# A change to a kernel

A Trainium2 kernel in raw Bass. Each change is traced through the code before it is run; then its result is given, and at the end why.

## The inputs

From the reference program:

~~~python
D_MODEL = 1024
BATCH = 1
SEQ = 1024
DEPTH = 2
CHUNK = 64
Q_BLOCK = 128
F32 = jnp.float32
HEAD_DIM = 64
N_HEADS_SB = 8
N_HEADS_FOX = 8
FORGET_BIAS = 3.0
N_HEADS_DSA = 16
DSA_LATENT = 192
DSA_ROPE = 64
DSA_KEY_DIM = DSA_ROPE + DSA_LATENT
DSA_V_HEAD = 64
IDX_HEADS = 16
IDX_DIM = 64
IDX_TOPK = 256
IDX_SCALE = (IDX_HEADS * IDX_DIM) ** -0.5
ROPE_THETA = 500000.0
D_FF = 2816
CONV_WIDTH = 3
LN_EPS = 1e-5
ALPHA = (2 * DEPTH) ** 0.25
BETA = (8 * DEPTH) ** -0.25
W_IN_AB = 3 * (N_HEADS_SB + N_HEADS_FOX) * HEAD_DIM + N_HEADS_FOX
W_IN_C = N_HEADS_DSA * DSA_KEY_DIM + DSA_ROPE + DSA_LATENT + IDX_HEADS * IDX_DIM + IDX_DIM + IDX_HEADS
kernel_name = 'hybrid_stickbreak_fox_dsa_convffn'
_drawn_inputs = setup_inputs
def setup_inputs(seed: int = 0) -> dict:
    key = jax.random.key(seed)
    ks = jax.random.split(key, 32)
    nrm = lambda k, shape, scale: jax.random.normal(k, shape, F32) * scale
    offsets = jax.random.randint(ks[1], (BATCH, 1), 0, 4096, dtype=jnp.int32)
    positions = (offsets + jnp.arange(SEQ, dtype=jnp.int32)[None, :]).astype(jnp.int32)
    inp = {'x': nrm(ks[0], (BATCH, SEQ, D_MODEL), 1.0), 'positions': positions}
    d_in = D_MODEL ** -0.5
    inp['l0_w_in'] = nrm(ks[2], (D_MODEL, W_IN_AB), d_in)
    inp['l0_b_f'] = FORGET_BIAS + nrm(ks[3], (N_HEADS_FOX,), 0.1)
    inp['l0_w_o'] = nrm(ks[4], (D_MODEL, D_MODEL), d_in * BETA)
    inp['l0_ln1_g'] = 1.0 + nrm(ks[5], (D_MODEL,), 0.02)
    inp['l0_ln1_b'] = nrm(ks[6], (D_MODEL,), 0.02)
    inp['l0_w_up'] = nrm(ks[7], (D_MODEL, 2 * D_FF), d_in)
    inp['l0_conv_w'] = nrm(ks[8], (CONV_WIDTH, D_FF), CONV_WIDTH ** -0.5)
    inp['l0_conv_b'] = nrm(ks[9], (D_FF,), 0.02)
    inp['l0_w_down'] = nrm(ks[10], (D_FF, D_MODEL), D_FF ** -0.5 * BETA)
    inp['l0_ln2_g'] = 1.0 + nrm(ks[11], (D_MODEL,), 0.02)
    inp['l0_ln2_b'] = nrm(ks[12], (D_MODEL,), 0.02)
    inp['l1_w_in'] = nrm(ks[13], (D_MODEL, W_IN_C), d_in)
    inp['l1_w_uv'] = nrm(ks[14], (N_HEADS_DSA, DSA_LATENT, DSA_V_HEAD), DSA_LATENT ** -0.5)
    inp['l1_w_o'] = nrm(ks[15], (N_HEADS_DSA * DSA_V_HEAD, D_MODEL), (N_HEADS_DSA * DSA_V_HEAD) ** -0.5 * BETA)
    inp['l1_ln1_g'] = 1.0 + nrm(ks[16], (D_MODEL,), 0.02)
    inp['l1_ln1_b'] = nrm(ks[17], (D_MODEL,), 0.02)
    inp['l1_w_up'] = nrm(ks[18], (D_MODEL, 2 * D_FF), d_in)
    inp['l1_conv_w'] = nrm(ks[19], (CONV_WIDTH, D_FF), CONV_WIDTH ** -0.5)
    inp['l1_conv_b'] = nrm(ks[20], (D_FF,), 0.02)
    inp['l1_w_down'] = nrm(ks[21], (D_FF, D_MODEL), D_FF ** -0.5 * BETA)
    inp['l1_ln2_g'] = 1.0 + nrm(ks[22], (D_MODEL,), 0.02)
    inp['l1_ln2_b'] = nrm(ks[23], (D_MODEL,), 0.02)
    return inp
def setup_inputs(seed=0):
    import zlib
    import numpy as np
    out = dict(_drawn_inputs(seed))
    spreads = {}
    factors = {'l0_b_f': 64.0,
     'l0_conv_b': 8.0,
     'l0_ln2_g': 2.688,
     'l1_ln1_g': 2.785,
     'l1_ln1_b': 2.782,
     'l1_conv_b': 8.0,
     'l1_ln2_g': 7.971,
     'l1_ln2_b': 8.211}
    for name, (base, spread) in spreads.items():
        noise = np.random.default_rng([zlib.crc32(name.encode()), seed]).standard_normal(out[name].shape)
        drawn = base * np.exp(spread * noise) if base else spread * noise
        out[name] = __import__('jax').numpy.asarray(drawn.astype(out[name].dtype))
    for name, factor in factors.items():
        out[name] = (out[name] * factor).astype(out[name].dtype)
    return out
~~~

## The kernel

This version passes the check below. Parts that the changes do not touch are left out, as marked.

~~~python
import numpy as np
from contextlib import ExitStack
import concourse.bass as bass
from concourse import mybir
F32 = mybir.dt.float32
BF16 = mybir.dt.bfloat16
I32 = mybir.dt.int32
ALU = mybir.AluOpType
ACT = mybir.ActivationFunctionType
AX = mybir.AxisListType
P = 128
D_MODEL = 1024
SEQ = 1024
DEPTH = 2
KT = D_MODEL // P
TB = SEQ // P
HALF = SEQ // 2
# ... lines 18 to 43 left out
BLOCKS = LATE_BLOCKS + EARLY_BLOCKS
# ... lines 45 to 73 left out
class Feed:
    def __init__(self, uses, used, dram, pieces, iters, counted=True):
# ... lines 76 to 78 left out
        for slot, _ in pieces:
# ... lines 80 to 93 left out
def program(nc, t_in, out):
    with ExitStack() as ctx:
# ... lines 96 to 109 left out
        def sem(name):
            return nc.alloc_semaphore(name)
# ... lines 112 to 137 left out
        def banks(b):
            return ps[:, b:b + 2, :].rearrange("p a n -> p (a n)")
# ... lines 140 to 181 left out
        def split_piece(pool, feed, n, i):
# ... lines 183 to 188 left out
            pool.tensor_tensor(w_lo[slot][:, 0:cols], w_stage[slot][:, 0:cols], w_hi[slot][:, 0:cols],
                               ALU.subtract).then_inc(w_split[slot], 1)
# ... lines 191 to 202 left out
        def products(pe, feed, n, i, bank, act_hi, act_lo, k0, k1, first, last):
            slot = feed.slot(n)
            pe.wait_ge(w_split[slot], feed.use(n, i) + 1)
            for k in range(k0, k1):
                wh = w_hi[slot][:, (k - k0) * P:(k - k0 + 1) * P]
                wl = w_lo[slot][:, (k - k0) * P:(k - k0 + 1) * P]
                for m, (w, a) in enumerate(((wh, act_hi), (wh, act_lo), (wl, act_hi))):
                    for h in range(2):
                        mm = pe.matmul(ps[:, bank + h, :], w, a[:, k, h * HALF:(h + 1) * HALF],
# ... lines 212 to 214 left out
        def row_product(pe, feed, n, bank, act_hi, act_lo, b, k, tiles):
            slot = feed.slot(n)
            rows = slice(b * P, (b + 1) * P)
            for m, (a, w) in enumerate(((act_hi, w_hi), (act_hi, w_lo), (act_lo, w_hi))):
                for h in range(2):
                    mm = pe.matmul(ps[:, bank + h, :], a[:, k, rows], w[slot][:, h * HALF:(h + 1) * HALF],
# ... lines 221 to 234 left out
        def product_part(pe, feed, n, h, ks):
            slot, bank = feed.slot(n), 2 * n
            for k in ks:
                wh, wl = w_hi[slot][:, k * P:(k + 1) * P], w_lo[slot][:, k * P:(k + 1) * P]
                for m, (w, a) in enumerate(((wh, xt_hi), (wh, xt_lo), (wl, xt_hi))):
                    mm = pe.matmul(ps[:, bank + h, :], w, a[:, k, h * HALF:(h + 1) * HALF],
# ... lines 241 to 244 left out
        def run_phases(*phases):
            with nc.Block() as block:
                @block.sync
                def _(sp):
# ... lines 249 to 251 left out
                def _(pool):
# ... lines 253 to 255 left out
                def _(pe):
# ... lines 257 to 259 left out
                def _(act):
# ... lines 261 to 263 left out
                def _(dve):
                    for p in phases:
                        p["vector"](dve)
        room = Room(arena)
# ... lines 268 to 300 left out
        def start_scalar(act):
# ... lines 302 to 305 left out
            for k in range(KT):
                act.wait_ge(s_xt[k], 16)
                act.activation(xt_hi[:, k, :], xt_f[:, k, :], ACT.Copy).then_inc(s_xh, 1)
# ... lines 309 to 311 left out
            act.activation(gate_x[:, :], banks(0)[0:8, :], ACT.Identity, bias=gate_b[:, 0:1]).then_inc(s_gact, 1)
# ... lines 313 to 318 left out
        def start_gpsimd(pool):
# ... lines 320 to 340 left out
            pool.tensor_tensor(wf_lo[:, :, :], wf_f[:, :, :], wf_hi[:, :, :], ALU.subtract).then_inc(s_wfl, 1)
# ... lines 342 to 344 left out
        def start_tensor(pe):
            pe.wait_ge(s_wfl, 1)
            for k in range(KT):
                pe.wait_ge(s_xl, k + 1)
                for h in range(2):
                    for m, (w, a) in enumerate(((wf_hi, xt_hi), (wf_hi, xt_lo), (wf_lo, xt_hi))):
                        mm = pe.matmul(ps[0:8, h, :], w[:, k, :], a[:, k, h * HALF:(h + 1) * HALF],
                                       start=(k == 0 and m == 0), stop=(k == KT - 1 and m == 2))
            mm.then_inc(s_gmm, 1)
        def start_vector(dve):
# ... lines 355 to 358 left out
            for k in range(KT):
                dve.wait_ge(s_xh, k + 1)
                dve.tensor_tensor(xt_lo[:, k, :], xt_f[:, k, :], xt_hi[:, k, :], ALU.subtract).then_inc(s_xl, 1)
# ... lines 362 to 370 left out
            gthen(dve.tensor_tensor_scan(gate_c[:, :], gate_m[:, :], gate_a[:, :], 0.0, ALU.add, ALU.subtract))
            for r in range(3):
                gthen(dve.tensor_copy(gate_p[:, :], gate_c[:, :]))
                gthen(dve.tensor_copy(cum_rows[32 * r:32 * r + 8, :], gate_p[:, :]))
                if r < 2:
                    gthen(dve.tensor_tensor(gate_c[:, :], gate_c[:, :], gate_p[:, :], ALU.subtract))
# ... lines 377 to 382 left out
        room = Room(arena)
# ... lines 384 to 413 left out
        def proj_half(pe, e, pair, units):
            n, bank = e // 2, proj_bank(e, pair)
            first = isinstance(pair, int) and pair == 0
            for u in units:
# ... lines 418 to 422 left out
                if e < 4:
                    h = e % 2
                    wh, wl = w_hi[n][:, u * P:(u + 1) * P], w_lo[n][:, u * P:(u + 1) * P]
                    for m, (w, a) in enumerate(((wh, xt_hi), (wh, xt_lo), (wl, xt_hi))):
                        mm = pe.matmul(ps[:, bank, :], w, a[:, u, h * HALF:(h + 1) * HALF],
# ... lines 428 to 448 left out
        def proj_dst(e, pair):
            if e < 4:
                hi, lo = ((nq_hi, nq_lo), (nk_hi, nk_lo))[e // 2]
                cols = slice(e % 2 * HALF, (e % 2 + 1) * HALF)
                return hi[:, cols], lo[:, cols], ps[:, proj_bank(e, pair), :]
# ... lines 454 to 456 left out
        def proj_evac_hi(act, e, pair):
            hi, _, src = proj_dst(e, pair)
# ... lines 459 to 464 left out
            act.activation(hi, src, ACT.Copy).then_inc(s_pjh, 1)
        def proj_evac_lo(dve, e, pair):
            hi, lo, src = proj_dst(e, pair)
            dve.wait_ge(s_pjh, 6 * pair + e + 1)
            dve.tensor_tensor(lo, src, hi, ALU.subtract).then_inc(s_pjl, 1)
# ... lines 470 to 499 left out
        class Turning:
            def __init__(self, tag, prob, pt_hi, pt_lo, group_done):
# ... lines 502 to 505 left out
                self.lo = sem(f"{tag}_turned_lo")
                assert BATCHES % 2 == 0
            def turn(self, pe, pair, t, weights, ready):
                pe.wait_ge(weights, ready)
                for n, j0, m in batch_list(t):
                    wait_if(pe, self.lo, BATCHES * pair + n - 1)
# ... lines 512 to 519 left out
            def write_hi(self, act, pair, t):
                for n, j0, m in batch_list(t):
                    hi, _, src = self.views(t, n, j0, m)
# ... lines 523 to 525 left out
                    act.activation(hi, src, ACT.Copy).then_inc(self.hi, 1)
            def write_lo(self, dve, pair, t):
                for n, j0, m in batch_list(t):
                    hi, lo, src = self.views(t, n, j0, m)
                    dve.wait_ge(self.hi, BATCHES * pair + n + 1)
                    dve.tensor_tensor(lo, src, hi, ALU.subtract).then_inc(self.lo, 1)
# ... lines 532 to 542 left out
        def pair_tensor(pe, pair, kind, prev, project):
            for slot in slots_of(kind, prev, 5):
# ... lines 545 to 567 left out
                for part, cuts in enumerate((((0, 3), (0, 1)), ((3, TB), (1, TB // 2)))):
# ... lines 569 to 575 left out
                    if part == 0:
                        pe.wait_ge(turning.lo, BATCHES * p + batches_through(4 * group + 3))
# ... lines 578 to 603 left out
        def pair_scalar(act, pair, kind, prev, project):
            if kind == "fox" and prev == "sb":
                act.preload_act_table_set("natural_log_exp_and_others")
            for slot in slots_of(kind, prev, 5):
# ... lines 608 to 614 left out
                if found:
                    p, group = found
                    _, _, rows, other = mix_views(group, p)
                    act.wait_ge(s_pv, 4 * p + group + 1)
                    act.activation(mix_t[rows, :], ps[other, 7, :], ACT.Copy).then_inc(s_ot, 1)
                found = group_in(slot, 5, pair, kind, prev)
                if found:
                    p, group = found
                    hi, _, rows, _ = mix_views(group, p)
                    act.wait_ge(s_os, 4 * p + group + 1)
                    act.activation(hi, ps[rows, 7, :], ACT.Copy).then_inc(s_oh, 1)
# ... lines 626 to 640 left out
                if kind == "sb":
                    scores = banks(2 * (t % 2))[:, 0:n]
# ... lines 643 to 649 left out
                if two_back == "fox":
                    w = prob[t2 % 4][:, 0:n2]
                    act.wait_ge(s_ri, STEPS * (p2 - N_SB // 2) + t2 + 1)
                    act.activation(w, w, ACT.Copy, scale=row_inv[:, t2 % 4:t2 % 4 + 1]).then_inc(s_wfox, 1)
                if kind == "fox":
                    act.wait_ge(s_nm, STEPS * (pair - N_SB // 2) + t + 1)
                    act.wait_ge(turning.made, turning.prob_free(pair, t))
                    act.activation(prob[t % 4][:, 0:n], banks(2 * (t % 2))[:, 0:n], ACT.Exp, scale=SB_SCALE,
                                   bias=neg_max[:, t % 4:t % 4 + 1],
                                   accum_out=row_sum[:, t % 4:t % 4 + 1]).then_inc(s_sfree, 1)
        def pair_vector(dve, pair, kind, prev, project):
            own = pair - N_SB // 2
            for slot in slots_of(kind, prev, 5):
# ... lines 663 to 665 left out
                if kind == "fox":
                    dve.wait_ge(s_qk, STEPS * pair + t + 1)
                    dve.tensor_reduce(row_max[:, t % 4:t % 4 + 1], banks(2 * (t % 2))[:, 0:n], AX.X,
# ... lines 669 to 676 left out
                if found:
                    p, group = found
                    _, _, rows, _ = mix_views(group, p)
# ... lines 680 to 682 left out
                if found:
                    p, group = found
                    hi, lo, rows, _ = mix_views(group, p)
                    dve.wait_ge(s_oh, 4 * p + group + 1)
                    dve.tensor_tensor(lo, ps[rows, 7, :], hi, ALU.subtract).then_inc(s_ol, 1)
# ... lines 688 to 703 left out
        def split_qkv_lo(pool, n, pair):
            pool.wait_ge(w_cast[n], feed_qkv.use(n, pair) + 1)
            pool.tensor_tensor(w_lo[n][:, :], w_stage[n][:, :], w_hi[n][:, :], ALU.subtract).then_inc(w_split[n], 1)
# ... lines 707 to 844 left out
        def back_and_norm(tag, feed, tiles, act_hi, act_lo, names, free_at, bank_of, next_feed, early, load_x=None,
# ... lines 846 to 977 left out
            def scalar_program(act):
                def deviation(i):
                    cell = ln_rstd[:, BLOCKS[i]:BLOCKS[i] + 1]
                    act.wait_ge(s_ve, TB * at + i + 1)
                    act.activation(cell, cell, ACT.Sqrt).then_inc(s_sd, 1)
                def highs(i):
                    act.wait_ge(s_nt, TB * at + i + 1)
                    b = BLOCKS[i]
                    for h, (hi, _, src) in enumerate(turned_views(i)):
                        act.activation(hi, src, ACT.Copy).then_inc(s_nh, 1)
                        if spill is not None:
                            act.activation(xt_f32[:, 4 * h:4 * h + 4, b * P:(b + 1) * P], src,
                                           ACT.Copy).then_inc(s_nf, 1)
# ... lines 991 to 1010 left out
            def vector_program(dve):
                def accumulate(i):
# ... lines 1013 to 1016 left out
                    dve.scalar_tensor_tensor(x_res[:, b, :], x_res[:, b, :], ALPHA, banks(bank_of[j]), ALU.mult,
                                             ALU.add).then_inc(s_acc, 1)
                    dve.wait_ge(s_acc, TB * at + i + 1)
                    for h in range(2):
                        dve.bn_stats(ln_stats[:, b, 6 * h:6 * h + 6],
                                     x_res[:, b, h * HALF:(h + 1) * HALF]).then_inc(s_st, 1)
# ... lines 1023 to 1026 left out
                def normalize(i):
# ... lines 1028 to 1030 left out
                    dve.scalar_tensor_tensor(x_res[:, b, :], x_res[:, b, :], ln_mv[:, b, 0:1], g_rows[:, :],
                                             ALU.subtract, ALU.mult).then_inc(s_g, 1)
# ... lines 1033 to 1038 left out
                def lows(i):
                    for h, (hi, lo, src) in enumerate(turned_views(i)):
# ... lines 1041 to 1043 left out
                        dve.tensor_tensor(lo, src, hi, ALU.subtract).then_inc(s_nl, 1)
# ... lines 1045 to 1080 left out
        sums_hi, sums_lo = [[side(f"token_sum_{n}{q}", [P, 4, HALF], BF16) for q in range(3)] for n in ("hi", "lo")]
        mixed_hi, mixed_lo, last_hi, last_lo = [[None, None] for _ in range(4)]
        for a in range(2):
            last_hi[a], last_lo[a] = [side(f"up_operand_{n}{a}", [P, HALF], BF16) for n in ("hi", "lo")]
        mixed_hi[0], mixed_lo[0] = [side(f"mixed_{n}0", [P, SEQ], BF16) for n in ("hi", "lo")]
        assert side.at <= res_at + 32 * KB
        x_spilled = [nc.dram_tensor(f"x_spilled{n}", (P, TB, D_MODEL), F32, kind="Internal").ap() for n in range(2)]
        room = Room(after_hid)
        conv = [room(f"conv{a}", [P, SEQ], F32) for a in range(2)]
        first_product = [room(f"first_product{a}", [P, HALF], F32) for a in range(2)]
        shared, early_part = [room(n, [P, HALF], F32) for n in ("shared_part", "early_part")]
        mixed_hi[1], mixed_lo[1] = [room(f"mixed_{n}1", [P, SEQ], BF16) for n in ("hi", "lo")]
# ... lines 1093 to 1102 left out
        def feed_forward_up(layer, feed, conv_rows, next_feed):
            gate_late, gate_early, up_early, up_late = 1, 0, 2, 3
            late, early = slice(HALF, SEQ), slice(0, HALF)
# ... lines 1106 to 1116 left out
            def gpsimd_program(pool):
                def lows_of(n):
# ... lines 1119 to 1121 left out
                    pool.tensor_tensor(w_lo[n][:, :], w_stage[n][:, :], w_hi[n][:, :], ALU.subtract).then_inc(w_split[n], 1)
                pool.wait_ge(s_ts, 4 * layer + 1)
                pool.tensor_tensor(xt_f32[:, lower, early], xt_f32[:, upper, early], xt_f32[:, lower, early],
                                   ALU.subtract).then_inc(s_ts, 1)
# ... lines 1126 to 1128 left out
                pool.tensor_tensor(xt_f32[:, upper, late], xt_f32[:, upper, late], xt_f32[:, upper, early],
                                   ALU.subtract).then_inc(s_ts, 1)
                for m in range(2 * PLAIN, FT):
# ... lines 1132 to 1134 left out
                    x, y = w_stage[lead][:, 0:HALF], w_stage[lead][:, HALF:SEQ]
                    z, w = w_stage[trail][:, 0:HALF], w_stage[trail][:, HALF:SEQ]
                    pool.wait_ge(w_loaded[lead], 16 * (feed.use(lead, i) + 1))
                    pool.wait_ge(s_wh, 2 * j + 1)
                    pool.tensor_tensor(w_lo[lead][:, :], w_stage[lead][:, :], w_hi[lead][:, :],
                                       ALU.subtract).then_inc(s_wlo, 1)
                    pool.wait_ge(w_loaded[trail], 16 * (feed.use(trail, i) + 1))
                    pool.wait_ge(s_wh, 2 * j + 2)
                    pool.tensor_tensor(last_lo[a][:, :], w, last_hi[a][:, :], ALU.subtract).then_inc(s_wlo, 1)
# ... lines 1144 to 1146 left out
                    pool.tensor_tensor(z, x, z, ALU.subtract).then_inc(s_ws, 1)
                    pool.wait_ge(s_ws, 4 * j + 2)
                    pool.tensor_tensor(x, w, x, ALU.subtract).then_inc(s_ws, 1)
                    pool.wait_ge(s_ws, 4 * j + 3)
                    pool.tensor_tensor(y, y, x, ALU.subtract).then_inc(s_ws, 1)
                    pool.wait_ge(s_ws, 4 * j + 4)
                    pool.wait_ge(w_cast[lead], feed.use(lead, i) + 1)
                    pool.tensor_tensor(mixed_lo[a][:, :], w_stage[lead][:, :], mixed_hi[a][:, :],
                                       ALU.subtract).then_inc(w_split[lead], 1)
                    pool.wait_ge(w_cast[trail], feed.use(trail, i) + 1)
                    pool.tensor_tensor(w_lo[trail][:, :], w_stage[trail][:, :], w_hi[trail][:, :],
                                       ALU.subtract).then_inc(w_split[trail], 1)
                split_first(pool, next_feed)
            def tensor_program(pe):
# ... lines 1161 to 1174 left out
                for m in range(2 * PLAIN, FT):
# ... lines 1176 to 1178 left out
                    left, right = slice(0, HALF), slice(HALF, SEQ)
# ... lines 1180 to 1207 left out
            def scalar_program(act):
                def token_hi(n, dst, ks, cols, order):
# ... lines 1210 to 1212 left out
                    act.activation(dst, xt_f32[:, ks, cols], ACT.Copy).then_inc(s_th, 1)
                def plain_hi(n):
                    act.wait_ge(w_loaded[n], 16 * (feed.use(n, 1) + 1))
                    act.wait_ge(w_used[n], feed.used(n, 1))
                    act.activation(w_hi[n][:, :], w_stage[n][:, :], ACT.Copy).then_inc(w_cast[n], 1)
# ... lines 1218 to 1220 left out
                def hidden_hi(m):
                    act.wait_ge(s_hm, pairs0 + m + 1)
                    act.activation(hid_hi[:, m, :], conv[m % 2][:, :], ACT.Copy).then_inc(s_hh, 1)
                def plain_operands(m):
# ... lines 1225 to 1229 left out
                    act.activation(w_hi[lead][:, :], w_stage[lead][:, :], ACT.Copy).then_inc(s_wh, 1)
# ... lines 1231 to 1233 left out
                    act.activation(last_hi[a][:, :], w_stage[trail][:, HALF:SEQ], ACT.Copy).then_inc(s_wh, 1)
                def mixed_operands(m):
# ... lines 1236 to 1241 left out
                    act.activation(mixed_hi[a][:, :], w_stage[lead][:, :], ACT.Copy).then_inc(w_cast[lead], 1)
                    act.wait_ge(w_used[trail], feed.used(trail, i))
                    act.activation(w_hi[trail][:, :], w_stage[trail][:, :], ACT.Copy).then_inc(w_cast[trail], 1)
                def copy_first(m):
# ... lines 1246 to 1249 left out
                    act.activation(first_product[a][:, :], ps[:, 4 * a + up_late, :], ACT.Copy).then_inc(s_p1, 1)
# ... lines 1251 to 1279 left out
            def vector_program(dve):
                def token_lo(dst, hi, ks, cols, order):
                    dve.wait_ge(s_th, 4 * layer + order)
                    dve.tensor_tensor(dst, xt_f32[:, ks, cols], hi, ALU.subtract).then_inc(s_tl, 1)
                def taps(m):
                    a, i = place(m)
                    gate = banks(4 * a)
# ... lines 1287 to 1299 left out
                def gated(m):
# ... lines 1301 to 1306 left out
                    dve.tensor_tensor(conv[a][:, :], conv[a][:, :], banks(4 * a + 2), ALU.mult).then_inc(s_hm, 1)
                def hidden_lo(m):
                    dve.wait_ge(s_hh, pairs0 + m + 1)
                    dve.tensor_tensor(hid_lo[:, m, :], conv[m % 2][:, :], hid_hi[:, m, :], ALU.subtract).then_inc(s_hl, 1)
# ... lines 1311 to 1342 left out
                dve.tensor_tensor(xt_f32[:, lower, late], xt_f32[:, lower, early], xt_f32[:, lower, late],
                                  ALU.subtract).then_inc(s_ts, 1)
                taps(0)
                dve.wait_ge(s_ts, 4 * layer + 2)
                dve.tensor_tensor(xt_f32[:, upper, early], xt_f32[:, upper, early], xt_f32[:, lower, late],
                                  ALU.subtract).then_inc(s_ts, 1)
# ... lines 1349 to 1398 left out
            back_and_norm("dn0", feed_down0, FT, hid_hi, hid_lo, (t_in["l0_ln2_g"], t_in["l0_ln2_b"]),
                          after_hid, (0, 4, 2, 6), feed_small, early_small(feed_small), after=up_products_done(0), load_x=x_spilled[0], rotary=True)]
        span = [(i + 1) * P for i in range(TB)]
        at_of = [sum(span[:i]) for i in range(TB)]
        picky = [i for i in range(TB) if (i + 1) * P > TOPK]
        sc_at = {i: at_of[i] - at_of[picky[0]] for i in picky}
        room = Room(arena)
        lat_hi, lat_lo = [room(n, [P, 2, SEQ], BF16) for n in ("lat_hi", "lat_lo")]
        hide = room("hide", [P, sum(span)], BF16)
        w_idx = room("w_idx", [P, TB, IDX_HEADS], F32)
        score = room("score", [P, sum(span[i] for i in picky)], F32)
        val_at = room.at
        rope_q = [room(n, [ROPE, SEQ], F32) for n in ("rope_q_cos", "rope_q_sin")]
        after_score = room.at
        rope_i = [room(n, [P, SEQ], F32) for n in ("rope_i_cos", "rope_i_sin")]
        qi = [[room(f"qi{b}{hh}", [P, SEQ], BF16) for hh in range(2)] for b in range(2)]
# ... lines 1415 to 1420 stand in the diff
        s_sw5 = [sem(f"strip_swapped{b}") for b in range(2)]
        s_w5 = sem("w_idx_written")
        s_iq, s_ir, s_ia = sem("idx_product"), sem("idx_relu"), sem("idx_added")
        IDX_STEPS = 2 * len(picky)
        Q_BANK = (4, 6, 0, 2)
        SMALL_LOWS = 3
        def idx_step(g):
            s, t = g // IDX_STEPS, g % IDX_STEPS
            return s, t // len(picky), picky[t % len(picky)], 2 * (g % 2)
        def strip_bank(s):
            return 4 + 2 * (s % 2)
        def strip_lows(s):
            return SMALL_LOWS + 2 * (s + 1)
        def swaps_through(s):
            return (64 if s % 2 == 0 else 32) + 64 * (s // 2 + 1)
        def strip_unit(pe, feed, n, i, bank, k):
# ... lines 1437 to 1440 left out
            for m, (w, a) in enumerate(((wh, xt_hi), (wh, xt_lo), (wl, xt_hi))):
                for h in range(2):
                    mm = pe.matmul(ps[:, bank + h, :], w, a[:, k, h * HALF:(h + 1) * HALF],
# ... lines 1444 to 1459 left out
            split_piece(pool, feed_qidx, 0, 0)
            pool.wait_ge(s_tl5, 64)
            sine(strip_w[0][:, :], rope_i[1][:, :], 0, 64)
            split_piece(pool, feed_qidx, 1, 0)
            sine(strip_w[1][0:ROPE, :], rope_q[1][:, :], 1, 32)
            split_piece(pool, feed_qidx, 2, 0)
            split_piece(pool, feed_qidx, 3, 0)
            for s in range(KT):
                sine(strip_w[s % 2][:, :], rope_i[1][:, :], s % 2, swaps_through(s))
                if s < 4:
                    split_piece(pool, feed_qidx, s, 1)
                else:
                    split_piece(pool, feed_q, s - 4, 0)
        def index_tensor(pe):
            def scores(g):
                s, hh, i, bank = idx_step(g)
# ... lines 1476 to 1482 stand in the diff
                        mm = pe.matmul(ps[:, bank + c // 512, 0:w], qi[s % 2][hh][:, i * P:(i + 1) * P],
                                       keys[:, c:c + w], start=(m == 0), stop=(m == 1))
                mm.then_inc(s_iq, 1)
            for s in range(KT):
                if s == 0:
                    pe.wait_ge(s_l5, 1)
                elif s == 1:
                    pe.wait_ge(s_w5, 2)
                else:
                    pe.wait_ge(s_l5, strip_lows(s - 2))
                for k in range(KT):
                    strip_unit(pe, feed_qidx, s % 4, s // 4, strip_bank(s), k)
                    if s >= 2:
                        for t in range(IDX_STEPS * k // KT, IDX_STEPS * (k + 1) // KT):
                            scores(IDX_STEPS * (s - 2) + t)
            for r in range(2):
                pe.wait_ge(s_l5, strip_lows(KT - 2 + r))
                for k in range(KT):
                    strip_unit(pe, feed_q, r, 0, Q_BANK[r], k)
                    for t in range(IDX_STEPS * k // KT, IDX_STEPS * (k + 1) // KT):
                        scores(IDX_STEPS * (KT - 2 + r) + t)
        def index_scalar(act):
            def copy_strip(m, bank, b, heads, used, swapped, rotated):
                act.wait_ge(*used)
                wait_if(act, s_sw5[b], swapped)
                act.activation(strip_f[b][:, :], banks(bank), ACT.Copy).then_inc(s_f5, 1)
# ... lines 1509 to 1511 left out
                    to = a + 32 if a % 64 == 0 else a - 32
                    act.dma_start(strip_w[b][to:to + 32, :], strip_f[b][a:a + 32, :]).then_inc(s_sw5[b], 16)
            def small_used(n):
                return w_used[feed_small.slot(n)], feed_small.used(n, 0) + 1
            copy_strip(0, 0, 0, 2, small_used(0), 0, 0)
            copy_strip(1, 2, 1, 1, small_used(1), 0, 0)
            act.wait_ge(*small_used(2))
            act.activation(lat_hi[:, 1, :], banks(4), ACT.Copy).then_inc(s_h5, 1)
            act.wait_ge(*small_used(3))
            for h in range(2):
                src = ps[:, 6 + h, 0:4 * IDX_HEADS].rearrange("p (b n) -> p b n", b=4)
                act.activation(w_idx[:, 4 * h:4 * h + 4, :], src, ACT.Copy, scale=IDX_SCALE).then_inc(s_w5, 1)
            act.wait_ge(s_a5, 1)
            act.activation(ki_hi[:, :], banks(0), ACT.Copy).then_inc(s_h5, 1)
            act.wait_ge(s_a5, 2)
            act.activation(lat_hi[:, 0, :], banks(2), ACT.Copy).then_inc(s_h5, 1)
# ... lines 1528 to 1534 stand in the diff
                    act.wait_ge(s_iq, IDX_STEPS * (s - 1))
                for hh in range(2):
                    rows = slice(hh * IDX_DIM, (hh + 1) * IDX_DIM)
                    act.activation(qi[s % 2][hh][rows, :], banks(strip_bank(s))[rows, :], ACT.Copy).then_inc(s_h5, 1)
            for s in range(KT):
                copy_strip(2 + s, strip_bank(s), s % 2, 2,
                           (w_used[feed_qidx.slot(s % 4)], feed_qidx.used(s % 4, s // 4) + 1),
                           swaps_through(s) - 64, s + 1)
                for t in range(IDX_STEPS):
                    if s >= 1 and t < 5:
                        relu(IDX_STEPS * (s - 1) + t)
                    if t == 4:
                        highs(s)
                    if s >= 1 and t >= 5:
                        relu(IDX_STEPS * (s - 1) + t)
            for t in range(IDX_STEPS):
                relu(IDX_STEPS * (KT - 1) + t)
        def index_vector(dve):
            def cosine(m, bank, rows, tab):
                src = banks(bank)[0:rows, :]
                dve.wait_ge(s_f5, m + 1)
                dve.tensor_tensor(src, src, tab[0:rows, :], ALU.mult).then_inc(s_c5, 1)
            def rotate(m, bank, rows, b):
                src = banks(bank)[0:rows, :]
                dve.wait_ge(s_c5, m + 1)
                dve.wait_ge(s_s5, m + 1)
                dve.tensor_tensor(src, src, strip_w[b][0:rows, :], ALU.add).then_inc(s_a5, 1)
            def low(dst, hi, bank, n):
                dve.wait_ge(s_h5, n)
                dve.tensor_tensor(dst, banks(bank), hi, ALU.subtract).then_inc(s_l5, 1)
            dve.wait_ge(s_tl5, 64)
            cosine(0, 0, P, rope_i[0])
            cosine(1, 2, ROPE, rope_q[0])
            low(lat_lo[:, 1, :], lat_hi[:, 1, :], 4, 1)
            rotate(0, 0, P, 0)
            rotate(1, 2, ROPE, 1)
            low(ki_lo[:, :], ki_hi[:, :], 0, 2)
            low(lat_lo[:, 0, :], lat_hi[:, 0, :], 2, 3)
# ... lines 1573 to 1579 stand in the diff
                    dve.tensor_scalar(cell, src, w, None, ALU.mult).then_inc(s_ia, 1)
                else:
                    dve.wait_ge(s_ia, g - len(picky) + 1)
                    dve.scalar_tensor_tensor(cell, src, w, cell, ALU.mult, ALU.add).then_inc(s_ia, 1)
            def lows(s):
                for hh in range(2):
                    rows = slice(hh * IDX_DIM, (hh + 1) * IDX_DIM)
                    other = slice((1 - hh) * IDX_DIM, (2 - hh) * IDX_DIM)
                    dve.wait_ge(s_h5, SMALL_LOWS + 2 * s + hh + 1)
                    dve.tensor_tensor(qi[s % 2][hh][other, :], banks(strip_bank(s))[rows, :],
                                      qi[s % 2][hh][rows, :], ALU.subtract).then_inc(s_l5, 1)
            for s in range(KT):
                cosine(2 + s, strip_bank(s), P, rope_i[0])
                for t in range(IDX_STEPS):
                    if t == 3:
                        rotate(2 + s, strip_bank(s), P, s % 2)
                    if t == 7:
                        lows(s)
                    if s >= 1:
                        add(IDX_STEPS * (s - 1) + t)
            for t in range(IDX_STEPS):
                add(IDX_STEPS * (KT - 1) + t)
        q_dram = nc.dram_tensor("q_split", (2 * N_DSA, P, 2, SEQ), BF16, kind="Internal").ap()
        room = Room(after_score)
        q_now_at = (limit - 16 * KB) // 32 * 32
        q_room = Room(q_now_at)
        q_now = [q_room(f"q_now{h}", [P, 2, 2, SEQ], BF16) for h in range(2)]
        qs_f = [room(f"qs_f{b}", [P, SEQ], F32) for b in range(4)]
        qs_w = [room(f"qs_w{b}", [ROPE, SEQ], F32) for b in range(2)]
# ... lines 1609 to 1614 stand in the diff
        s_q7 = [sem(f"q_now_loaded{h}") for h in range(2)]
        s_qst = [sem(f"q_stored{r}") for r in range(4)]
        s_top, s_rep, s_hide = sem("best_found"), sem("best_taken"), sem("hide_written")
        val_room = Room(val_at)
# ... lines 1619 to 1624 stand in the diff
        def value_views(c):
            heads = slice(c % 2 * N_DSA // 2, (c % 2 + 1) * N_DSA // 2)
            return [v[:, c // 2, heads, :].rearrange("p h n -> p (h n)") for v in (val_hi, val_lo)] + [ps[:, chunk_bank(c), :]]
        def topk_sync(sp):
            def store(i):
                for r in range(4):
                    sp.wait_ge(s_ql, 4 * i + r + 1)
                    sp.dma_start(q_dram[4 * i + r], q_out[r][:, :, :]).then_inc(s_qst[r], 16)
            for n in range(4):
                load_piece(sp, feed_q, n, 1)
            store(0)
            for r in range(4):
                sp.wait_ge(s_qst[r], 16)
            for h in range(2):
                sp.dma_start(q_now[h][:, :, :, :],
                             q_dram[2 * h:2 * h + 2].rearrange("s p l t -> p s l t")).then_inc(s_q7[h], 16)
            with sp.Fori(2, feed_q.iters) as i:
# ... lines 1642 to 1651 left out
                    split(r, i + 1)
            for r in range(4):
                finish(r, feed_q.iters - 1)
                if r < 2:
                    split_values(r)
        def topk_tensor(pe):
            pe.wait_ge(s_ia, IDX_STEPS * KT)
            for r in range(2, 4):
                products(pe, feed_q, r, 0, Q_BANK[r], xt_hi, xt_lo, 0, KT, True, True)
            with pe.Fori(1, feed_q.iters) as i:
                for r in range(4):
                    pe.wait_ge(s_cp, 4 * i + r - 3)
                    products(pe, feed_q, r, i, Q_BANK[r], xt_hi, xt_lo, 0, KT, True, True)
            for n in range(2):
                pe.wait_ge(w_split[feed_uv.slot(n)], feed_uv.use(n, 0) + 1)
            for c in range(VAL_CHUNKS):
                b, half = c // 2, c % 2
# ... lines 1669 to 1675 stand in the diff
                    for m, (a, w) in enumerate(((lat_hi, w_hi), (lat_lo, w_hi), (lat_hi, w_lo))):
                        mm = pe.matmul(ps[:, chunk_bank(c), :], a[:, n, b * P:(b + 1) * P], w[slot][:, cols],
                                       start=(n == 0 and m == 0), stop=(n == 1 and m == 2))
                    if n == 0 and c == VAL_CHUNKS - 1:
                        mm.then_inc(w_used[slot], 1)
                if c < VAL_CHUNKS - 1:
                    mm.then_inc(s_val, 1)
                else:
                    mm.then_inc(w_used[slot], 1)
        def value_done(eng, c):
            if c < VAL_CHUNKS - 1:
                eng.wait_ge(s_val, c + 1)
            else:
                eng.wait_ge(w_used[feed_uv.slot(1)], feed_uv.used(1, 0) + 1)
        def topk_scalar(act):
            def split(r, i):
                act.wait_ge(w_loaded[r], 16 * (feed_q.use(r, i) + 1))
                act.wait_ge(w_used[r], feed_q.used(r, i))
                act.activation(w_hi[r][:, :], w_stage[r][:, :], ACT.Copy).then_inc(w_cast[r], 1)
            def finish(r, i):
                act.wait_ge(w_used[r], feed_q.used(r, i) + 1)
                act.wait_ge(s_ql, 4 * i)
                if r % 2 == 0:
                    act.activation(qs_w[r // 2][32:64, :], banks(Q_BANK[r])[0:32, :], ACT.Copy)
                    act.activation(qs_w[r // 2][0:32, :], banks(Q_BANK[r])[32:64, :], ACT.Copy).then_inc(s_cw6, 1)
                act.activation(qs_f[r][:, :], banks(Q_BANK[r]), ACT.Copy).then_inc(s_cp, 1)
                if r % 2 == 0:
                    act.wait_ge(s_ro, 2 * i + r // 2 + 1)
                else:
                    act.wait_ge(s_cp, 4 * i + r + 1)
                act.wait_ge(s_qst[r], 16 * i)
                act.activation(q_out[r][:, 0, :], qs_f[r][:, :], ACT.Copy).then_inc(s_qh, 1)
            def split_values(n):
                slot = feed_uv.slot(n)
                act.wait_ge(w_loaded[slot], 16 * (feed_uv.use(n, 0) + 1))
                act.wait_ge(w_used[slot], feed_uv.used(n, 0))
                act.activation(w_hi[slot][:, :], w_stage[slot][:, :], ACT.Copy).then_inc(w_cast[slot], 1)
            over_strips(act, split, finish, split_values)
            act.wait_ge(s_ql, 4 * feed_q.iters)
            for c in range(VAL_CHUNKS):
# ... lines 1716 to 1721 stand in the diff
                pool.wait_ge(w_used[r], feed_q.used(r, i))
                pool.wait_ge(w_cast[r], feed_q.use(r, i) + 1)
                pool.tensor_tensor(w_lo[r][:, :], w_stage[r][:, :], w_hi[r][:, :], ALU.subtract).then_inc(w_split[r], 1)
            def finish(r, i):
                if r % 2 == 0:
                    f, w = qs_f[r][0:ROPE, :], qs_w[r // 2][:, :]
                    m = 2 * i + r // 2
                    pool.wait_ge(s_cw6, m + 1)
                    pool.tensor_tensor(w, w, rope_q[1][:, :], ALU.mult).then_inc(s_si, 1)
                    pool.wait_ge(s_cp, 4 * i + r + 1)
                    pool.tensor_tensor(f, f, rope_q[0][:, :], ALU.mult).then_inc(s_co, 1)
                    pool.wait_ge(s_si, m + 1)
                    pool.wait_ge(s_co, m + 1)
                    pool.tensor_tensor(f, f, w, ALU.add).then_inc(s_ro, 1)
                pool.wait_ge(s_qh, 4 * i + r + 1)
                pool.tensor_tensor(q_out[r][:, 1, :], qs_f[r][:, :], q_out[r][:, 0, :],
                                   ALU.subtract).then_inc(s_ql, 1)
            def split_values(n):
                slot = feed_uv.slot(n)
                pool.wait_ge(w_loaded[slot], 16 * (feed_uv.use(n, 0) + 1))
                pool.wait_ge(w_used[slot], feed_uv.used(n, 0))
                pool.wait_ge(w_cast[slot], feed_uv.use(n, 0) + 1)
# ... lines 1744 to 1749 stand in the diff
                end = sc_at[i] + span[i]
                dve.memset(score[0:CHUNK, end - CHUNK:end], HIDDEN_SCORE).then_inc(s_rep, 1)
            with dve.Fori(0, TOPK // 8) as n:
                wait_apart(dve, (s_rep, len(picky)), (s_rep, len(picky) * (n + 1)))
                for c, i in enumerate(picky):
                    dve.max(best[:, c, :], score[:, sc_at[i]:sc_at[i] + span[i]]).then_inc(s_top, 1)
                wait_apart(dve, (s_top, len(picky)), (s_top, len(picky) * (n + 1)))
                for c, i in enumerate(picky):
                    cell = score[:, sc_at[i]:sc_at[i] + span[i]]
                    dve.match_replace(cell, best[:, c, :], cell, TAKEN_SCORE).then_inc(s_rep, 1)
            dve.wait_ge(s_rep, len(picky) * (TOPK // 8 + 1))
            for i in range(TB):
                cell = hide[:, at_of[i]:at_of[i] + span[i]]
                if i in picky:
                    dve.tensor_scalar(cell, score[:, sc_at[i]:sc_at[i] + span[i]], -2e38, MASKED, ALU.is_gt,
                                      ALU.mult).then_inc(s_hide, 1)
                else:
                    dve.memset(cell, 0.0).then_inc(s_hide, 1)
                    dve.wait_ge(s_hide, i + 1)
            for i in range(TB):
# ... lines 1770 to 1779 stand in the diff
        room = Room(after_qs)
        pt7_hi, pt7_lo = [[room(f"pt7_{n}{b}", [P, TB, P], BF16) for b in range(4)] for n in ("hi", "lo")]
        ctx = room("ctx", [P, TB, P], F32)
        v_now = [[room(f"v_now_{n}{hh}", [P, TB, 64], BF16) for n in ("hi", "lo")] for hh in range(2)]
        sum7, inv7 = [room(n, [P, 2, TB], F32) for n in ("sum7", "inv7")]
        assert room.at <= q_now_at
        t_qk, t_mx, t_nm, t_ex, t_ri = [sem(n) for n in
            ("lat_scores", "lat_masked_max", "lat_neg_max", "lat_exp", "lat_inverse")]
        t_tn, t_hi, t_lo = sem("lat_turned"), sem("lat_turned_hi"), sem("lat_turned_lo")
        t_pv, t_cx, t_ct = sem("lat_context"), sem("lat_normalized"), sem("lat_context_turned")
        s_uph, s_upl = sem("lat_context_hi"), sem("lat_context_lo")
        s_vn = sem("values_current")
        SUMS_LAG, PV_LAG, SCALE_LAG, CTX_LAG = 2, 4, 5, 6
        def lat_slots(kind):
            return range(STEPS if kind else CTX_LAG + 2)
        def turned_views(t, n, j0, m):
            return (pt7_hi[t % 4][:, j0:j0 + m, :], pt7_lo[t % 4][:, j0:j0 + m, :],
                    ps[:, 5 + n % 2, 0:m * P].rearrange("p (b n) -> p b n", b=m))
        def half_views(t, pair):
            cols = slice(HALF, SEQ) if t == 11 else slice(0, HALF)
# ... lines 1800 to 1808 left out
        def latent_tensor(pe, pair, kind, prev):
            for slot in lat_slots(kind):
                if kind:
                    t, i, hh = slot, query_block(slot), slot // 8
                    n = span[i]
# ... lines 1814 to 1842 left out
                if t in (11, 15):
                    blocks, _ = quad(t)
# ... lines 1845 to 1852 left out
                if t is not None:
                    if prev is None and t == 0:
                        pe.wait_ge(s_vl, VAL_CHUNKS)
# ... lines 1856 to 1862 left out
        def latent_scalar(act, pair, kind, prev):
            for slot in lat_slots(kind):
                p, t = steps_behind(act, pair, slot, kind, prev, SUMS_LAG + 1)
                if t is not None:
                    wait_if(act, t_pv, STEPS * p + t - 3)
                    for n, j0, m in batch_list(t):
                        hi, _, src = turned_views(t, n, j0, m)
                        act.wait_ge(t_tn, BATCHES * p + n + 1)
                        act.activation(hi, src, ACT.Copy).then_inc(t_hi, 1)
                p, t = steps_behind(act, pair, slot, kind, prev, CTX_LAG + 1)
                if t in (11, 15):
                    hi, _, src = half_views(t, p)
                    act.wait_ge(t_ct, 2 * p + (t == 15) + 1)
                    act.activation(hi, src, ACT.Copy).then_inc(s_uph, 1)
                p, t = steps_behind(act, pair, slot, kind, prev, 1)
                if t is not None:
                    i, hh = query_block(t), t // 8
                    n = span[i]
# ... lines 1881 to 1884 left out
        def latent_vector(dve, pair, kind, prev):
            for slot in lat_slots(kind):
                p, t = steps_behind(dve, pair, slot, kind, prev, SUMS_LAG + 1)
                if t is not None:
                    for n, j0, m in batch_list(t):
                        hi, lo, src = turned_views(t, n, j0, m)
                        dve.wait_ge(t_hi, BATCHES * p + n + 1)
                        dve.tensor_tensor(lo, src, hi, ALU.subtract).then_inc(t_lo, 1)
                if kind:
                    t, i = slot, query_block(slot)
                    n = span[i]
# ... lines 1896 to 1898 left out
                    dve.tensor_tensor_reduce(prob7[t % 4][:, 0:n], banks(2 * (t % 2))[:, 0:n],
# ... lines 1900 to 1917 left out
                if t in (11, 15):
                    hi, lo, src = half_views(t, p)
                    dve.wait_ge(s_uph, 2 * p + (t == 15) + 1)
                    dve.tensor_tensor(lo, src, hi, ALU.subtract).then_inc(s_upl, 1)
# ... lines 1922 to 1934 left out
                for h in range(2):
                    sp.wait_ge(t_qk, STEPS * (pair - 1) + 8 * (h + 1))
                    load_q(h, pair)
        def attend_gpsimd(pool):
            def values_now(hh, pair):
                for dst, src in zip(v_now[hh], (val_hi, val_lo)):
                    pool.tensor_copy(dst[:, :, :].unsqueeze(2), src[:, :, bass.ds(2 * pair + hh, 1), :]).then_inc(s_vn, 1)
            pool.wait_ge(s_vl, VAL_CHUNKS)
            for hh in range(2):
                values_now(hh, 0)
            split_first(pool, feed_o1)
            with pool.Fori(1, N_PAIRS) as pair:
                for hh in range(2):
                    pool.wait_ge(t_pv, STEPS * (pair - 1) + 8 * (hh + 1))
                    values_now(hh, pair)
        def attend_tensor(pe):
            pe.wait_ge(s_vl, VAL_CHUNKS - 4)
            all_latent_pairs(pe, latent_tensor)
        def attend_scalar(act):
            for r in range(4):
                act.wait_ge(s_qst[r], 16 * feed_q.iters)
            all_latent_pairs(act, latent_scalar)
        def attend_vector(dve):
            dve.wait_ge(s_ql, 4 * feed_q.iters)
            dve.wait_ge(s_hide, 2 * TB - len(picky))
            all_latent_pairs(dve, latent_vector)
        up1 = feed_forward_up(1, feed_up1, t_in["l1_conv"], feed_down1)
        run_phases(
            *layer0,
            phase(index_sync, index_gpsimd, index_tensor, index_scalar, index_vector),
            phase(topk_sync, topk_gpsimd, topk_tensor, topk_scalar, topk_vector),
            phase(attend_sync, attend_gpsimd, attend_tensor, attend_scalar, attend_vector),
            back_and_norm("o1", feed_o1, KT, xt_hi, xt_lo, (t_in["l1_ln1_g"], t_in["l1_ln1_b"]),
                          arena, (0, 2, 4, 6), feed_up1, early_strips(feed_up1), started=(s_upl, 2 * N_PAIRS), layer=1, spill=x_spilled[1]),
            up1,
            back_and_norm("dn1", feed_down1, FT, hid_hi, hid_lo, (t_in["l1_ln2_g"], t_in["l1_ln2_b"]),
                          after_hid, (0, 4, 2, 6), None, None, final=out, after=up_products_done(1), load_x=x_spilled[1],
                          layer=1))
# ... lines 1973 to 1989 left out
def kernel(**inputs):
# ... lines 1991 to 2023 left out
    for n in range(2):
# ... lines 2025 to 2029 left out
        for m in (1, 2):
            for q in "gb":
                d[f"l{n}_ln{m}_{q}"] = c(np.broadcast_to(a[f"l{n}_ln{m}_{q}"], (P, D_MODEL)))
# ... lines 2033 to 2041 left out
~~~

## The check

Each version is built for the chip and then run in the instruction-level simulator with its race detector on. The run must end, and the outputs must be finite and agree with the reference within bounds. A version can fail by a data race, a semaphore race, a deadlock, NaN or inf, wrong values, a read of memory that it has not written, or a refusal by the build. The simulator fills memory that was never written with NaN and refuses most reads of bytes that still belong to an earlier tile.

## Change 1, to the kernel above

~~~diff
--- before.py
+++ after.py
@@ -1415,6 +1415,7 @@
         ki_hi, ki_lo = [room(n, [P, SEQ], BF16) for n in ("ki_hi", "ki_lo")]
         strip_f = [room(f"strip_f{b}", [P, SEQ], F32) for b in range(2)]
         strip_w = [room(f"strip_w{b}", [P, SEQ], F32) for b in range(2)]
+        positive = [room(f"positive{b}", [P, SEQ], F32) for b in range(4)]
         s_tl5 = sem("tables_loaded")
         s_f5, s_c5, s_s5, s_a5, s_h5, s_l5 = [sem(n) for n in
             ("strip_copied", "strip_cos", "strip_sin", "strip_rotated", "strip_hi", "strip_lo")]
@@ -1476,7 +1477,7 @@
                 if g % IDX_STEPS == 0:
                     pe.wait_ge(s_l5, strip_lows(s))
                 if g >= 2:
-                    pe.wait_ge(s_ia, g - 1)
+                    pe.wait_ge(s_ir, g - 1)
                 for c in range(0, span[i], 512):
                     w = min(512, span[i] - c)
                     for m, keys in enumerate((ki_hi, ki_lo)):
@@ -1528,7 +1529,9 @@
             def relu(g):
                 s, hh, i, bank = idx_step(g)
                 act.wait_ge(s_iq, g + 1)
-                act.activation(banks(bank)[:, 0:span[i]], banks(bank)[:, 0:span[i]], ACT.Relu).then_inc(s_ir, 1)
+                if g >= 4:
+                    act.wait_ge(s_ia, g - 3)
+                act.activation(positive[g % 4][:, 0:span[i]], banks(bank)[:, 0:span[i]], ACT.Relu).then_inc(s_ir, 1)
             def highs(s):
                 act.wait_ge(s_a5, 2 + s + 1)
                 if s >= 2:
@@ -1573,7 +1576,7 @@
             dve.wait_ge(s_w5, 2)
             def add(g):
                 s, hh, i, bank = idx_step(g)
-                cell, src = score[:, sc_at[i]:sc_at[i] + span[i]], banks(bank)[:, 0:span[i]]
+                cell, src = score[:, sc_at[i]:sc_at[i] + span[i]], positive[g % 4][:, 0:span[i]]
                 w = w_idx[:, i, 2 * s + hh:2 * s + hh + 1]
                 dve.wait_ge(s_ir, g + 1)
                 if g < len(picky):
@@ -1609,6 +1612,7 @@
         after_qs = room.at
         q_out = [room(f"q_out{b}", [P, 2, SEQ], BF16) for b in range(4)]
         best = room("best", [P, len(picky), 8], F32)
+        val_f = [room(f"val_f{b}", [P, HALF], F32) for b in range(4)]
         s_cp, s_cw6, s_co, s_si, s_ro, s_qh, s_ql = [sem(n) for n in
             ("q_copied", "q_swapped", "q_cos", "q_sin", "q_rotated", "q_hi_written", "q_lo_written")]
         assert room.at <= q_now_at
@@ -1619,6 +1623,7 @@
         val_hi, val_lo = [val_room(n, [P, TB, N_DSA, 64], BF16) for n in ("val_hi", "val_lo")]
         assert val_room.at <= after_qs
         s_val, s_vh, s_vl = sem("values_projected"), sem("values_hi_written"), sem("values_lo_written")
+        s_vf = sem("values_copied")
         VAL_CHUNKS = 2 * TB
         def chunk_bank(c):
             return (c + Q_BANK[0]) % 8 if c < 8 else c % 8
@@ -1669,7 +1674,7 @@
                 if c < 8:
                     pe.wait_ge(s_cp, 4 * (feed_q.iters - 1) + c // 2 + 1)
                 else:
-                    pe.wait_ge(s_vl, (c + Q_BANK[0]) % 8 + 1)
+                    pe.wait_ge(s_vf, (c + Q_BANK[0]) % 8 + 1)
                 for n in range(2):
                     slot = feed_uv.slot(n)
                     cols = slice(half * HALF, (half + 1) * HALF)
@@ -1716,6 +1721,9 @@
                 hi, _, src = value_views(c)
                 value_done(act, c)
                 act.activation(hi, src, ACT.Copy).then_inc(s_vh, 1)
+                if c >= 4:
+                    act.wait_ge(s_vl, c - 3)
+                act.activation(val_f[c % 4][:, :], src, ACT.Copy).then_inc(s_vf, 1)
         def topk_gpsimd(pool):
             def split(r, i):
                 pool.wait_ge(w_loaded[r], 16 * (feed_q.use(r, i) + 1))
@@ -1744,6 +1752,11 @@
                 pool.tensor_tensor(w_lo[slot][:, :], w_stage[slot][:, :], w_hi[slot][:, :],
                                    ALU.subtract).then_inc(w_split[slot], 1)
             over_strips(pool, split, finish, split_values)
+            for c in range(VAL_CHUNKS):
+                hi, lo, _ = value_views(c)
+                pool.wait_ge(s_vh, c + 1)
+                pool.wait_ge(s_vf, c + 1)
+                pool.tensor_tensor(lo, val_f[c % 4][:, :], hi, ALU.subtract).then_inc(s_vl, 1)
         def topk_vector(dve):
             dve.wait_ge(s_ia, IDX_STEPS * KT)
             for i in picky:
@@ -1770,10 +1783,6 @@
                 if i not in picky:
                     end = at_of[i] + span[i]
                     dve.memset(hide[0:CHUNK, end - CHUNK:end], MASKED).then_inc(s_hide, 1)
-            for c in range(VAL_CHUNKS):
-                hi, lo, src = value_views(c)
-                dve.wait_ge(s_vh, c + 1)
-                dve.tensor_tensor(lo, src, hi, ALU.subtract).then_inc(s_vl, 1)
         room = Room(arena + 8 * KB + (sum(span) * 2 + 31) // 32 * 32)
         prob7 = [room(f"prob7_{b}", [P, SEQ], F32) for b in range(4)]
         assert room.at <= val_at
~~~

### Trace

1. Hunks in order.
 - `positive`: four [P, SEQ] F32 SBUF buffers after `strip_w` in the index room.
 - `scores`: the wait moves from `s_ia` to `s_ir`; banks 0 to 3.
 - `relu`: output goes to `positive[g % 4]`, with a new wait on `s_ia`.
 - `add`: reads `positive[g % 4]` instead of PSUM.
 - `val_f`: four [P, HALF] F32 buffers after `best`; new semaphore `s_vf`.
 - PE value chunks from 8 on wait on `s_vf` instead of `s_vl`.
 - ACT adds a copy of each chunk to `val_f[c % 4]`.
 - GpSimd gains the 16-chunk loop writing `lo`, raising `s_vl`; DVE loses that loop.

2. Score banks. With picky = 2..7, `IDX_STEPS` is 12 and g runs 0..95. `idx_step` gives bank `2 * (g % 2)`. For g=2 the PE waits `s_ir >= 1`, which is relu(0), the last reader of banks 0 and 1 now that `add` reads SBUF. For g=50 it waits 49, relu(48); for g=95, 94, relu(93). Each is the previous user of that bank pair. `topk_tensor` takes banks 0 and 2 after `pe.wait_ge(s_ia, IDX_STEPS * KT)`; every add follows its relu, so those banks are free. Closed.

3. Reuse of `positive`. relu(4) waits `s_ia >= 1`, add(0), the reader of `positive[0]`; relu(95) waits 92, add(91), reader of `positive[3]`. add(g) waits `s_ir >= g + 1`. Widths match: both sides use `0:span[i]` with the same g. First writes precede first reads. Closed.

4. Does the new `s_ia` wait close a cycle? Take s=1. ACT runs copy_strip(3), relu(0..3), then relu(4), which waits for add(0). DVE reaches add(0) after `cosine(3)`, which needs only the finished copy. `highs(1)` follows relu(4) and needs `rotate` at DVE t=3, after adds 0..2, whose relus are issued. relu(11) waits for add(7), after `lows(1)`, which needs `highs(1)`, issued earlier on ACT. The last relu run needs only adds behind it. No cycle.

5. Index space, as offsets from `arena`: `lat` 8192, `hide` 4608*2 = 9216, `w_idx` 512, `score` 4224*4 = 16896, so `val_at` = 34816. `rope_q` ends at 43008 (`after_score`), `rope_i` 51200, `qi` 59392, `ki` 63488, `strip_f` 71680, `strip_w` 79872, `positive` 96256. The phases share one `nc.Block`, so overlaps need semaphores. The topk room starts at 43008: `qs_f` to 59392, `qs_w` to 67584 (`after_qs`), `q_out` to 83968, `best` to 84160, `val_f` to 92352. `q_out[3]` lies on `positive[0]`; its writer, `finish(3, 0)`, waits on `w_used[3]`, from products issued after `s_ia >= 96`. `best` is DVE after the same wait. `val_f` comes after `s_ql`, and `q_now` after the store of `q_out[3]`. All closed on the late side. On the early side, relu(0) follows PE and DVE work of the index phase, behind the previous phase's use on those queues.

6. Topk space against the assert `room.at <= q_now_at`: the new end is 92352. The passing attend room ends at 67584 + 16384 (`pt7`) + 4096 (`ctx`) + 4096 (`v_now`) + 128 = 92288 and also asserts `<= q_now_at`. The new need is 64 bytes more than what that attend room demonstrates. The limit is in a left-out line; a refusal would need a slack below 64 bytes. Not settled, but improbable.

7. Value chunks on PE. Chunk 8 uses bank 0; `chunk_bank(4)` = 0, and it waits `s_vf >= 5`, chunk 4 copied. Chunk 12 uses bank 4, used by chunk 0; it waits for 1. Chunk 15 uses bank 7, used by chunk 3; it waits for 4. Both ACT reads of a chunk stand before its `s_vf` increment, and the Trainium skill states ACT's queue is strict FIFO. Closed.

8. `val_f` within the loop. ACT at c=4 waits `s_vl >= 1`, GpSimd done with chunk 0; at c=15 it waits 12, chunk 11 done with `val_f[3]`. GpSimd waits `s_vh` and `s_vf` at c+1. Its operands are all SBUF, so the rule that GpSimd cannot touch PSUM is kept. `hi`, `lo` and `val_f` are all 512 columns. No cycle: GpSimd has finished `over_strips` before ACT needs it.

9. Which waits leaned on the DVE loop? `attend_tensor` waits `s_vl >= VAL_CHUNKS - 4` = 12. Chunks 8..11 held banks 0..3, so those banks are free. Turned blocks in banks 5 and 6 need probabilities that ACT makes after its own value loop, which now holds all PSUM reads of values. PSUM is closed.

10. SBUF in the attend phase: what lies on `val_f`? Relative to `after_qs`: `pt7` 0..16384, `ctx` ..20480, `v_now` ..24576, `sum7` 24576..24640, `inv7` 24640..24704. `val_f[0]` starts at 16384 + 192 = 16576 and `val_f[3]` covers 22720..24768. So `sum7` and `inv7` lie entirely inside `val_f[3]`, columns 464..495, and `ctx` and `v_now` overlap `val_f[0..3]` too. In the base only `best`, a DVE buffer, reached past `q_out`.

11. `v_now` is written by GpSimd after `pool.wait_ge(s_vl, VAL_CHUNKS)`: ordered. `ctx` follows the value product, and PE has `pe.wait_ge(s_vl, VAL_CHUNKS)` for t = 0 of the first pair: that path is ordered if this wait guards the product, as its place suggests.

12. `sum7` and `inv7`: is their first write after GpSimd's read of `val_f[3]` for chunk 15? The row sum for t=0 belongs to the exponential, one slot behind in `latent_scalar`. Its exact lines, 1881 to 1884, are left out. ACT reaches it after its chunk 15 copy, whose wait is `s_vl >= 12`, and `attend_scalar` adds only `s_qst`. `attend_vector` waits `s_ql` and `s_hide`. PE began the scores at `s_vl >= 12`. So the chain scores, masked max, exponential for t=0 is ordered after chunk 11's low part only. GpSimd's `pool.tensor_tensor(lo, val_f[c % 4][:, :], hi, ALU.subtract)` at c=15 waits for `s_vf >= 16` and may still be reading columns 464..495 when the sum lands. Nothing printed between them requires `s_vl` 13 to 16. The PE wait for 16 belongs to the turning of t=0's probabilities, after the exponential.

13. Could an older order rescue this? DVE formerly finished all 16 low parts before its first attend instruction, so any DVE result carried that order. The removed block takes it away, and the work now sits on GpSimd, which attend's ACT and DVE consult only through the waits listed. `inv7` is derived from the sum.

14. Weighing: the index half closes, the value loop is internally sound, and the 64-byte space question is remote. The fault met first is the unordered pair on `val_f[3]` and `sum7`: a GpSimd read of chunk 15 against the first attend row-sum write. A race detector should report it even if the timing happens to be kind. The remaining doubt is the hidden lines around the exponential and the sum. The forecast is a data race in SBUF.

Verdict before the run: it fails with a data race (chance of passing: 9 in 100).

### Result

The version failed with a data race.

~~~text
RaceCondition: Single-core race (core 0)
WRITE(sum7_218) without proper synchronization with prior op READ(val_f3_198) which is Pool instruction #574, but this WRITE is only synchronized with Pool instructions through #570.
Prior Instruction I-2019 :  PL TensorTensor wait:S[values_copied]>=16 out=[dt.bfloat16@val_lo_200_set+7680:[[8192, 128], [1, 512]]] in=[dt.float32@val_f3_198_set:[[512, 128], [1, 512]], dt.bfloat16@val_hi_199_set+7680:[[8192, 128], [1, 512]]] op=AluOpType.subtract  update:S[values_lo_written]++1
Current Instruction I-19289 : ACT Activation wait:S[lat_neg_max]>=1 out=[dt.float32@prob7_0_201_set:[[1024, 128], [1, 1024]], dt.float32@sum7_218_set+7:[[16, 128], [1, 1]]] in=[dt.float32@prob7_0_201_set:[[1024, 128], [1, 1024]], dt.float32@neg_max_57_set:[[4, 128], [1, 1]], 0.0625, 0] func=ActivationFunctionType.Exp  update:S[lat_exp]++1
~~~

## Trying a fix

Step 12 found this fault: `sum7_218` is the ACT write, `val_f3_198` the Pool read #574 for chunk 15, while ACT is ordered only through #570, chunk 11. ACT needs the full `s_vl` count; a wait in `attend_scalar` supplies it before every row sum and keeps the GpSimd loop.

~~~diff
--- before.py
+++ after.py
@@ -1963,4 +1963,5 @@
             for r in range(4):
                 act.wait_ge(s_qst[r], 16 * feed_q.iters)
+            act.wait_ge(s_vl, VAL_CHUNKS)
             all_latent_pairs(act, latent_scalar)
         def attend_vector(dve):
~~~

All 16 low parts complete before the first attend exponential writes `sum7`; `inv7` likely follows through the exponential's semaphore. ACT has issued every high part and `val_f` copy before this wait, so GpSimd can reach 16 and no cycle forms. No space or count changes. The risk left is a hidden fault in attend on `ctx` or `inv7`, whose guarding lines are left out, or a later phase; the index phase already ran past. Chance of passing: 88 in 100.

The patched version passed the check.

The run confirms that the wait for all 16 low parts closes the reported race and brings no deadlock; the patched version was not run on a chip. It cures the fault: GpSimd is done with `val_f` before the first row sum. It gives up the overlap of GpSimd's last four subtracts with ACT's first attend work, while PE may still start scores at 12. That `inv7` follows was a guess at left-out lines, marked likely.

## Why change 1 failed

The rule, from the code, is that a write to memory reused by another engine must be ordered after its last reader, by the writer's own wait or by a chain of waits. The Trainium skill's architecture page says engines synchronize only through semaphores and calls unsynced access a real hazard. Before the change the low-part loop ran on DVE, ahead of its attend instructions, and read PSUM, so it had no buffer under `sum7`.

On a chip a row sum landing early would corrupt `val_lo`; how often is not run.

The trace in hindsight. Steps 10 and 12 decided it, and both hold: step 10 by adding up the attend room, step 12 by finding that no wait orders the first row sum after chunk 15's read.

The result settles step 6's doubt about space, since the kernel was built. Step 12 rested on left-out lines for the row sum, and the message shows that instruction. `inv7` is not named. The patched version orders the activation that produces the sum, and so `inv7` if it is derived from that sum as step 13 assumes. Step 11 assumed where the PE wait guards, and step 5's early-side claim, that `relu(0)` comes behind the previous phase's use, relied on previous-phase lines that are not printed. The patched version passed with both as they were.

To carry over. When a change adds buffers to a room whose bytes a later phase reuses, and gives their last read to another engine, lay out both rooms in bytes and check that each overlapping write is ordered, by its own wait or through other engines, after the last read of the bytes it covers; a count that only freed PSUM banks may fall short of that read.
